# A change to a kernel

A Trainium2 kernel in raw Bass for eight cores. Each change is traced through the code before it is run; then its result is given, and at the end why.

## The inputs

From the reference program:

~~~python
D_MODEL = 2048
BATCH = 1
SEQ = 16384
DEPTH = 1
MIX_WIDTH = D_MODEL
CONV_WIDTH = D_MODEL // 2
ATTN_WIDTH = MIX_WIDTH - CONV_WIDTH
HEAD_DIM = 64
N_HEADS = ATTN_WIDTH // HEAD_DIM
N_KV_HEADS = 2
GQA_GROUP = N_HEADS // N_KV_HEADS
KV_WIDTH = N_KV_HEADS * HEAD_DIM
CONV_KERNEL = 31
WINDOW = 128
BLOCK = 128
ROPE_THETA = 500000.0
ROTARY_DIM = HEAD_DIM // 4
RMS_EPS = 1e-6
LN_EPS = 1e-5
NEG_INF = -1e30
SPLIT_SIZES = (ATTN_WIDTH, KV_WIDTH, KV_WIDTH, ATTN_WIDTH,
               CONV_WIDTH, CONV_WIDTH, CONV_WIDTH)
IN_COLS = sum(SPLIT_SIZES)
SPLIT_POINTS = tuple(int(v) for v in np.cumsum(SPLIT_SIZES)[:-1])
kernel_name = "hymba_conformer_swa_sink_hybrid"
def setup_inputs(seed: int = 0) -> dict:
    key = jax.random.key(seed)
    ks = jax.random.split(key, 16)
    f32 = jnp.float32
    x = jax.random.normal(ks[0], (BATCH, SEQ, D_MODEL), f32)
    positions = jnp.broadcast_to(jnp.arange(SEQ, dtype=jnp.int32), (BATCH, SEQ))
    pre_norm_g = 1.0 + 0.05 * jax.random.normal(ks[1], (DEPTH, D_MODEL), f32)
    w_in = jax.random.normal(ks[2], (DEPTH, D_MODEL, IN_COLS), f32) * D_MODEL ** -0.5
    b_in = 0.02 * jax.random.normal(ks[3], (DEPTH, IN_COLS), f32)
    sinks = jax.random.normal(ks[4], (DEPTH, N_HEADS), f32)
    w_dw = jax.random.normal(ks[5], (DEPTH, CONV_KERNEL, CONV_WIDTH), f32) * CONV_KERNEL ** -0.5
    b_dw = 0.02 * jax.random.normal(ks[6], (DEPTH, CONV_WIDTH), f32)
    conv_ln_g = 1.0 + 0.05 * jax.random.normal(ks[7], (DEPTH, CONV_WIDTH), f32)
    conv_ln_b = 0.02 * jax.random.normal(ks[8], (DEPTH, CONV_WIDTH), f32)
    w_pw = jax.random.normal(ks[9], (DEPTH, CONV_WIDTH, CONV_WIDTH), f32) * CONV_WIDTH ** -0.5
    b_pw = 0.02 * jax.random.normal(ks[10], (DEPTH, CONV_WIDTH), f32)
    w_out = jax.random.normal(ks[11], (DEPTH, MIX_WIDTH, D_MODEL), f32) * MIX_WIDTH ** -0.5
    b_out = 0.02 * jax.random.normal(ks[12], (DEPTH, D_MODEL), f32)
    post_norm_g = 1.0 + 0.05 * jax.random.normal(ks[13], (DEPTH, D_MODEL), f32)
    return {"x": x, "positions": positions, "pre_norm_g": pre_norm_g, "w_in": w_in, "b_in": b_in,
            "sinks": sinks, "w_dw": w_dw, "b_dw": b_dw, "conv_ln_g": conv_ln_g, "conv_ln_b": conv_ln_b,
            "w_pw": w_pw, "b_pw": b_pw, "w_out": w_out, "b_out": b_out, "post_norm_g": post_norm_g}
~~~

## The kernel

This version passes the check below. Parts that the changes do not touch are left out, as marked.

~~~python
import contextlib
import numpy as np
import concourse.bass as bass
import concourse.mybir as mybir
from concourse.bass_utils import run_bass_kernel_spmd
F32 = mybir.dt.float32
BF16 = mybir.dt.bfloat16
I32 = mybir.dt.int32
U8 = mybir.dt.uint8
U16 = mybir.dt.uint16
ALU = mybir.AluOpType
AF = mybir.ActivationFunctionType
D = 2048
# ... lines 14 to 17 left out
SUP = 1024
# ... lines 19 to 64 left out
def out_steps(s):
    first = [("Y", 0, 0), ("Y", 1, 0), ("Y", 0, 1), ("Y", 1, 1), ("Y", 0, 2), ("Y", 0, 3), ("FIN", 0), ("Y", 1, 2),
             ("Y", 1, 3), ("FIN", 1)]
    if s == 1:
        rest = []
        for j in range(2, 7):
            rest += [("Y", j, n) for n in range(4)] + [("FIN", j)]
        return first + rest + [("LAST", 7)]
# ... lines 73 to 81 stand in the diff
        if st[0] != "Y":
            continue
        if k == 3:
            out.append(("NORM", 1))
        if k in P1_AT:
            t = P1_AT[k]
            if t < 8:
                out.append(("NORM", t + 1))
            if t == 8:
                out.append(("BQ",))
        k += 1
    return out + [("KVW",)]
def build_program():
    nc = bass.Bass("TRN2", target_bir_lowering=False)
    x_ext = nc.dram_tensor("x_ext", [TPC + HALO, D], F32, kind="ExternalInput").ap()
    pos_t = nc.dram_tensor("pos_t", [128, NTIL], I32, kind="ExternalInput").ap()
    w_in = nc.dram_tensor("w_in", [128, 16 * INC], F32, kind="ExternalInput").ap()
    w_out = nc.dram_tensor("w_out", [128, 16 * D], F32, kind="ExternalInput").ap()
    w_pw = nc.dram_tensor("w_pw", [128, 8 * 1024], F32, kind="ExternalInput").ap()
    cpack_d = nc.dram_tensor("cpack", [128, NCP], F32, kind="ExternalInput").ap()
    gpre_d = nc.dram_tensor("gpre_bc", [128, D], F32, kind="ExternalInput").ap()
    gpost_d = nc.dram_tensor("gpost_bc", [128, D], F32, kind="ExternalInput").ap()
    bout_d = nc.dram_tensor("bout_bc", [128, D], F32, kind="ExternalInput").ap()
    bqkv_d = nc.dram_tensor("bqkv_bc", [128, 1280], F32, kind="ExternalInput").ap()
    out_d = nc.dram_tensor("out", [TPC, D], F32, kind="ExternalOutput").ap()
    scr = nc.dram_tensor("scr", [2, 128, HW], BF16, kind="Internal").ap()
    def wv(src, col0, ncols, k0=0, nk=16, kt=16):
        return src[:, col0 * kt + k0 * ncols:col0 * kt + (k0 + nk) * ncols].rearrange("p (k n) -> p k n", n=ncols)
    with contextlib.ExitStack() as stack:
        O_XT = 9216
        O_MIX = O_XT + 36864
        O_WB = O_MIX + 32768
        O_Y = O_WB + 32768
        O_Z = O_Y + 32768
        O_KV = O_Z + 16384
        O_CV = O_KV + 7168
        O_AT = O_CV + 17920
        ARENA = O_AT + 26624
# ... lines 120 to 123 left out
        def mk(off, shape, dt):
            n = int(np.prod(shape))
            nb = n * _esz(dt)
            assert off % 4 == 0 and off + nb <= ARENA, (off, nb)
            ap = arena[:, off:off + nb].bitcast(dt)
            if len(shape) == 2:
                ap = ap.rearrange("p (a b) -> p a b", b=shape[1])
            elif len(shape) == 3:
                ap = ap.rearrange("p (a b c) -> p a b c", b=shape[1], c=shape[2])
            elif len(shape) == 4:
                ap = ap.rearrange("p (a b c d) -> p a b c d", b=shape[1], c=shape[2], d=shape[3])
            return ap
# ... lines 136 to 145 left out
        bp = Bump(0, O_XT)
# ... lines 147 to 167 left out
        XT = [mk(O_XT, [16, 1152], BF16), mk(O_XT, [16, 1024], BF16)]
        MIX = mk(O_MIX, [16, SUP], BF16)
        mixc = [mk(O_MIX + k * 2048, [SUP], BF16) for k in range(16)]
        WQ0 = mk(O_WB, [2, 16, 256], BF16)
        WBUF = [mk(O_WB + i * 16384, [16, 512], BF16) for i in range(2)]
        WHALF = [[mk(O_WB + i * 16384 + h * 8192, [8, 512], BF16) for h in range(2)] for i in range(2)]
        WO = [mk(O_Y + i * 16384, [16, 512], BF16) for i in range(2)]
        KVW = mk(O_Z, [16, 256], BF16)
        kT = mk(O_KV, [2, 1152], BF16)
        V = mk(O_KV + 4608, [9, 2, 64], BF16)
        yT = [[mk(O_Y + c * 4096 + h * 2048, [512], F32) for h in range(2)] for c in range(8)]
# ... lines 179 to 186 left out
        rr_us = [mk(O_CV + o_, [NTIL, 8], F32) for o_ in (2048, 5120)]
# ... lines 188 to 191 left out
        at = Bump(O_CV, O_AT)
        qf = [at([512], F32) for _ in range(2)]
        kvf = [at([256], F32) for _ in range(3)]
        kb2 = [at([2, 2, 64], BF16) for _ in range(3)]
        at0, at1 = Bump(at.p, O_AT), Bump(at.p, O_AT)
        qb = [[a([512], BF16) for _ in range(n)] for a, n in ((at0, 4), (at1, 2))]
        rt1 = [[a([8, 2, 8], F32) for _ in range(2)] for a in (at0, at1)]
        rt2 = [[a([8, 2, 8], F32) for _ in range(2)] for a in (at0, at1)]
        rk1 = [[a([2, 2, 8], F32) for _ in range(2)] for a in (at0, at1)]
        rk2 = [[a([2, 2, 8], F32) for _ in range(2)] for a in (at0, at1)]
        bq = [mk(O_Z + 8192, [1024], F32), mk(O_XT + 32768, [1024], F32)]
# ... lines 203 to 209 stand in the diff
        junk = mk(O_AT + 12288, [D], BF16)
        eb = [mk(O_AT + i * 4096, [8, 128], F32) for i in range(2)]
        pn = [mk(O_AT + 8192 + i * 2048, [8, 128], BF16) for i in range(2)]
        ptb = mk(O_AT + 12288, [8, 128], BF16)
        ptc = [mk(O_AT + o_, [8, 128], BF16) for o_ in (14336, 22528, 24576)]
        ub = [mk(O_AT + 16384 + i * 1408, [352], F32) for i in range(2)]
        vb = [mk(O_AT + 19200 + i * 1408, [352], F32) for i in range(2)]
        ysum = [mk(O_MIX + 24576 + i * 2048, [512], F32) for i in range(2)]
# ... lines 218 to 221 left out
        lnb = Bump(O_AT, ARENA)
# ... lines 223 to 225 left out
        yf = [mk(O_Z, [D], F32), mk(O_Z + 8192, [D], F32), mk(O_AT + 16384, [D], F32)]
        gpost = mk(O_KV + 8192, [D], F32)
        bout = mk(O_KV + 16384, [D], F32)
        xr7 = mk(O_AT, [D], F32)
        zq = [mk(O_XT + i * 2048, [512], F32) for i in range(4)]
        junk_l = mk(O_XT + 8192, [512], F32)
        def sem(name):
            return stack.enter_context(nc.semaphore(name))
        l_gpre, l_pos, l_cpa, l_cpb, l_bkv, l_bq = [sem("l_" + n) for n in ("gpre", "pos", "cpa", "cpb", "bkv", "bq")]
        l_x = [sem("l_x%d" % i) for i in range(5)]
        l_kvw = [sem("l_kvw%d" % i) for i in range(2)]
        l_wq = [sem("l_wq%d" % i) for i in range(4)]
        l_wb = [sem("l_wb%d" % i) for i in range(2)]
        l_wh = [[sem("l_wh%d%d" % (i, h)) for h in range(2)] for i in range(2)]
        l_pw = [sem("l_pw%d" % i) for i in range(2)]
        l_w3 = [sem("l_w3%d" % i) for i in range(2)]
        l_wo = [sem("l_wo%d" % i) for i in range(2)]
        l_gpost, l_bout, l_xr = sem("l_gpost"), sem("l_bout"), sem("l_xr")
# ... lines 244 to 250 stand in the diff
        m_ga, m_val, m_gate, m_cv, m_s, m_o = [sem("m_" + n) for n in ("ga", "val", "gate", "cv", "s", "o")]
        m_gc, m_st, m_pw, m_y = [sem("m_" + n) for n in ("gc", "st", "pw", "y")]
        a_ss, a_rms, a_xt, a_sin, a_kp, a_kt, a_qt = [sem("a_" + n) for n in ("ss", "rms", "xt", "sin", "kp", "kt", "qt")]
        a_ga, a_val, a_tanh, a_ex, a_sink, a_cv, a_sq = [sem("a_" + n) for n in ("ga", "val", "tanh", "ex", "sink", "cv", "sq")]
        a_gc, a_mean, a_sd, a_z, a_ys, a_yr = [sem("a_" + n) for n in ("gc", "mean", "sd", "z", "ys", "yr")]
        v_one, v_id, v_tab, v_gb, v_rcp, v_xn, v_xt = [sem("v_" + n) for n in ("one", "id", "tab", "gb", "rcp", "xn", "xt")]
        v_kf, v_km, v_kr, v_kd, v_v, v_qf, v_qm, v_qb = [sem("v_" + n) for n in ("kf", "km", "kr", "kd", "v", "qf", "qm", "qb")]
        v_const, v_h, v_flag, v_dg = [sem("v_" + n) for n in ("const", "h", "flag", "dg")]
        v_sel, v_add, v_max, v_nm, v_si, v_den, v_rden, v_pm, v_o = [
            sem("v_" + n) for n in ("sel", "add", "max", "nm", "si", "den", "rden", "pm", "o")]
        v_msq, v_var, v_rstd, v_ld, v_lm, v_mix = [sem("v_" + n) for n in ("msq", "var", "rstd", "ld", "lm", "mix")]
        v_y, v_yrc, v_yz, v_zg, v_zo = [sem("v_" + n) for n in ("y", "yrc", "yz", "zg", "zo")]
        g_qm, g_qb, g_pn, g_tail, g_ys, g_qs, g_kvt = [sem("g_" + n) for n in ("qm", "qb", "pn", "tail", "ys", "qs", "kvt")]
# ... lines 264 to 269 left out
        def x_place(i):
            s, n = (0, i) if i < 9 else (1, i - 9)
            slot = n % len(xs[s])
            return s, slot, 16 * (n // len(xs[s]) + 1 + (0 if s == 0 else (2, 2, 2)[slot]))
        bank_of = {}
        def pe_program(e):
# ... lines 276 to 282 left out
            def next_bank(stage, i, by, value):
                b = rot["list"][rot["i"] % len(rot["list"])]
                rot["i"] += 1
                wait_bank(b, stage, i, by, value)
                return b
# ... lines 288 to 293 left out
            def kv_tile(s, j, i, b):
                c0 = xcol(s, j)
                for k in range(16):
# ... lines 297 to 303 left out
                    mm = e.matmul(out=bank[b][:, 0:256], lhsT=XT[s][:, k, c0:c0 + 128], rhs=KVW[:, k, :],
                                  start=(k == 0), stop=(k == 15))
                mm.then_inc(m_kv, 1)
            def k_turn(n, slot, b):
                e.wait_ge(v_kd, n + 1)
                for g in range(2):
                    mm = e.transpose(out=bank_bf[b][:, g * 128:(g + 1) * 128],
                                     in_=kb2[slot][:, g, :, :].rearrange("p a d -> p (a d)"), identity=ident)
                mm.then_inc(m_kt, 1)
            def q_tile(s, g, j, b):
                c0 = xcol(s, j)
                if s == 0:
# ... lines 316 to 322 stand in the diff
                                      rhs=WQ0[:, :, k, :], start=(k == 0), stop=(k == 15))
                    else:
                        mm = e.matmul(out=bank[b], lhsT=XT[s][:, k, c0:c0 + 128], rhs=WBUF[1][:, k, :],
                                      start=(k == 0), stop=(k == 15))
                mm.then_inc(m_q, 1)
            def q_turn(n):
                b = next_bank("qt", n, a_qt, n + 1)
                e.wait_ge(v_qb, 8 + n + 1)
                for t in range(4):
                    mm = e.transpose(out=bank_bf[b][:, t * 128:(t + 1) * 128],
                                     in_=qb[1][n % 2][:, t * 128:(t + 1) * 128], identity=ident)
                mm.then_inc(m_qt, 1)
            def first_half_qkv():
# ... lines 336 to 343 left out
                def step(name, n):
                    if name == "B":
# ... lines 346 to 348 left out
                        e.wait_ge(v_xn, n + 1)
                        wait_bank(bs[0], "xa", n, a_xt, n + 1)
                        wait_bank(bs[1], "xb", n, v_xt, n + 1)
                        xt_tile(xns[0][n % 2], bs, n)
                    elif name in ("Ea", "Eb"):
                        free.append(at_b["B", n][name == "Eb"])
# ... lines 355 to 358 left out
                    elif name == "K1":
                        free.append(at_b["KV", n])
                    elif name == "KT":
                        b = at_b["KT", n] = free.pop(0)
                        wait_bank(b, "kt", n, a_kt, n + 1)
                        k_turn(n, n % 3, b)
                    elif name == "KE":
                        free.append(at_b["KT", n])
                    elif name in ("QA", "QB"):
                        h = int(name == "QB")
                        if h == 0:
                            at_b["Q", n] = free.pop(0)
                            wait_bank(at_b["Q", n], "q", n, v_qf, n + 1)
                        b = at_b["Q", n]
                        c0 = xcol(0, ORDER[n])
                        for k in range(16):
# ... lines 375 to 380 left out
                            mm = e.matmul(out=bank[b][:, h * 256:(h + 1) * 256], lhsT=XT[0][:, k, c0:c0 + 128],
                                          rhs=WQ0[:, h, k, :], start=(k == 0), stop=(k == 15))
                        if h == 1:
                            mm.then_inc(m_q, 1)
                    elif name == "QF":
                        free.append(at_b["Q", n])
# ... lines 387 to 389 left out
                e.wait_ge(l_wb[1], 16)
                for j in range(1, 9):
                    q_tile(0, 1, j, next_bank("q", 7 + j, v_qf, 8 + j))
                    if j < 3:
                        for name, n in step_b[j - 1]:
                            step(name, n)
            def second_half_qkv():
                rot["list"] = list(range(8))
                e.wait_ge(l_wq[0], 32)
                e.wait_ge(l_wq[1], 32)
                for j in range(1, 9):
# ... lines 401 to 419 stand in the diff
                        e.wait_ge(l_wb[c // 4], (16, 32)[c // 4] + s * (32, 80)[c // 4])
                    for t2 in range(2):
                        b = next_bank("ga", 16 * s + 2 * c + t2, a_ga, 16 * s + 2 * c + t2 + 1)
                        c0 = xcol(s, 1) + t2 * 512
                        for k in range(16):
                            mm = e.matmul(out=bank[b], lhsT=WBUF[c // 4][:, k, (c % 4) * 128:(c % 4 + 1) * 128],
# ... lines 426 to 432 stand in the diff
                wbuf, o = WBUF[(c // 2) % 2], (c % 2) * 256
                bv = next_bank("val", i, a_val, i + 1)
                for k in range(16):
                    if gi == 0 and c % 2 == 0:
                        if c < 4 and k == 0:
                            e.wait_ge(l_wb[c // 2], (32, 48)[c // 2] + s * (32, 80)[c // 2])
                        if c >= 4 and k % 8 == 0:
                            e.wait_ge(l_wh[c // 2 % 2][k // 8], 16 + s * (32, 16)[c // 2 % 2])
                    mm = e.matmul(out=bank[bv][:, 0:n], lhsT=wbuf[:, k, o:o + 128], rhs=XT[s][:, k, st:st + n],
                                  start=(k == 0), stop=(k == 15))
                mm.then_inc(m_val, 1)
                bg = next_bank("gate", i, a_tanh, i + 1)
                for k in range(16):
                    mm = e.matmul(out=bank[bg][:, 0:n], lhsT=wbuf[:, k, o + 128:o + 256], rhs=XT[s][:, k, st:st + n],
                                  start=(k == 0), stop=(k == 15))
                mm.then_inc(m_gate, 1)
            def conv_taps(s, c, t2):
                by = next_bank("cv", 16 * s + 2 * c + t2, a_cv, 16 * s + 2 * c + t2 + 1)
                if t2 == 0:
                    e.wait_ge(v_dg, 8 * s + c + 1)
                    e.wait_ge(l_rs, 64 * (8 * s + c + 1))
# ... lines 454 to 459 left out
            def scores(s, u):
                g, j = units[u]
                if u == 0:
                    e.wait_ge(a_kt, (9, 17)[s])
# ... lines 464 to 467 left out
                for t in range(4):
                    for eh in range(2):
# ... lines 470 to 472 left out
                        mm = e.matmul(out=bank[b][:, (t % 2) * 256:(t % 2) * 256 + 256],
                                      lhsT=MIX[64 * eh:64 * eh + 64, 4 * g + t, (j - 1) * 128:j * 128],
# ... lines 475 to 477 left out
            def values(s, u):
# ... lines 479 to 482 left out
                for kb in range(2):
                    kt = j - 1 + kb
                    e.wait_ge(v_pm, 2 * (16 * s + u) + kb + 1)
                    for eh in range(2):
                        for dq in range(2):
                            q4 = eh * 2 + dq
                            mm = e.matmul(out=bank[OB][32 * q4:32 * q4 + 32, :], lhsT=V[:, kt, g, 32 * dq:32 * dq + 32],
# ... lines 490 to 497 left out
            def conv_gates(s, c):
                for t2 in range(2):
                    b = next_bank("gc", 16 * s + 2 * c + t2, a_gc, 16 * s + 2 * c + t2 + 1)
                    c0 = xcol(s, 1) + t2 * 512
                    for k in range(16):
                        if t2 == 0 and c == 0 and k % 8 == 0:
                            e.wait_ge(l_wh[0][k // 8], 32 + 32 * s)
                        if t2 == 0 and c == 4 and k == 0:
                            e.wait_ge(l_wb[1], 64 + 80 * s)
                        mm = e.matmul(out=bank[b], lhsT=WBUF[c // 4][:, k, (c % 4) * 128:(c % 4 + 1) * 128],
                                      rhs=XT[s][:, k, c0:c0 + 512], start=(k == 0), stop=(k == 15))
# ... lines 509 to 546 left out
            def pointwise(s):
                for c2 in range(8):
                    if c2 % 4 == 0:
                        e.wait_ge(l_pw[c2 // 4], 16 * (s + 1))
                    for t2 in range(2):
                        b = next_bank("pw", 16 * s + 2 * c2 + t2, v_mix, 16 * s + 2 * c2 + t2 + 1)
# ... lines 553 to 558 left out
            def out_projection(s):
                at_y = 0
                met = set()
                for st in out_steps(s):
                    if st[0] in ("Y", "LAST"):
                        for n in ([st[2]] if st[0] == "Y" else range(4)):
# ... lines 565 to 572 left out
                            b = next_bank("y", 32 * s + at_y - 1, v_y, 32 * s + at_y)
                            for k in range(16):
                                if n < 2 and n not in met:
                                    e.wait_ge(l_wo[n], 16 * (s + 1))
                                if n == 2 and n not in met:
                                    e.wait_ge(l_wb[1], 80 + 80 * s)
# ... lines 579 to 583 left out
                                mm = e.matmul(out=bank[b], lhsT=MIX[:, k, j * 128:(j + 1) * 128], rhs=rhs[:, k, :],
# ... lines 585 to 592 left out
                glu_attention(s)
                layer_norm(s)
                pointwise(s)
                out_projection(s)
        def act_program(e):
            def sum_squares(i):
                s, slot, landed = x_place(i)
                sm = smp[(i if s == 0 else i - 9) % 4]
# ... lines 601 to 612 stand in the diff
                c0 = xcol(s, j)
                e.wait_ge(m_xt, 2 * i + 1)
                e.copy(out=XT[s][:, 0:8, c0:c0 + 128],
                       in_=bank_bf[bank_of["xa", i]].rearrange("p (k n) -> p k n", n=128)).then_inc(a_xt, 1)
            def k_pass(i, slot):
                e.wait_ge(v_kf, i + 1)
                e.copy(out=kb2[slot][:, :, 0, 16:64],
                       in_=kvf[slot][:, 0:128].rearrange("p (h d) -> p h d", d=64)[:, :, 16:64]).then_inc(a_kp, 1)
            def k_copy(i, j):
                e.wait_ge(m_kt, i + 1)
                e.copy(out=kT[:, :, j * 128:(j + 1) * 128],
                       in_=bank_bf[bank_of["kt", i]][:, 0:256].rearrange("p (g n) -> p g n", n=128)).then_inc(a_kt, 1)
            def q_copy(n):
                g, j = units[n]
                e.wait_ge(m_qt, n + 1)
                e.copy(out=MIX[:, 4 * g:4 * g + 4, (j - 1) * 128:j * 128],
                       in_=bank_bf[bank_of["qt", n]][:, 0:512].rearrange("p (t n) -> p t n", n=128)).then_inc(a_qt, 1)
            def first_half_qkv():
                def step(name, n):
# ... lines 632 to 641 left out
                        k_pass(n, n % 3)
                    elif name == "KE":
                        k_copy(n, ORDER[n])
                e.wait_ge(v_one, 1)
                e.activation(out=smp[3][:, 0:1], in_=onesr[:, 0:1], func=AF.Sqrt)
                for name, n in step_a:
                    step(name, n)
                for part in step_b:
# ... lines 650 to 669 stand in the diff
                        if s == 0:
                            e.wait_ge(v_qf, 16)
                        else:
                            e.wait_ge(l_out[1], 16 * 3)
                    for t2 in range(2):
                        i = 16 * s + 2 * c + t2
                        e.wait_ge(m_ga, i + 1)
# ... lines 677 to 683 stand in the diff
                    e.wait_ge(v_nm, w + 1)
                    if w >= 2:
                        e.wait_ge(g_pn, w - 1)
                for h in range(4 * part, 4 * part + 4):
                    e.activation(out=eu[:, h, :], in_=SV[:, h, 0, :], func=AF.Exp, scale=0.125, bias=st["nm"][:, h:h + 1],
                                 accum_out=st["rsum"][:, h:h + 1]).then_inc(a_ex, 1)
                if part == 1:
                    e.wait_ge(v_si, w + 1)
# ... lines 692 to 712 left out
            def conv_out(s, c, t2):
# ... lines 714 to 720 left out
                e.activation(out=qsum[t2] if c == 0 else sq[t2], in_=yT[c][t2], func=AF.Square).then_inc(a_sq, 1)
# ... lines 722 to 759 left out
            def out_projection(s):
                at_y = fins = 0
                for st in out_steps(s):
                    if st[0] == "Y":
                        at_y += 1
                    elif st[0] == "FIN":
# ... lines 766 to 768 left out
                        sm = smb[2 + j % 2]
                        e.wait_ge(v_y, 32 * s + at_y)
                        e.activation(out=MIX[:, :, j * 128:(j + 1) * 128],
                                     in_=yf[Y_OF[s][j]].rearrange("p (k n) -> p k n", n=128), func=AF.Square,
                                     accum_out=sm[:, 0:1]).then_inc(a_ys, 1)
                        e.wait_ge(a_ys, i + 1)
                        e.activation(out=sm[:, 1:2], in_=sm[:, 0:1], func=AF.Sqrt, scale=1.0 / D, bias=RMS_EPS).then_inc(a_yr, 1)
                    elif st[0] == "NORM":
                        sum_squares(8 + st[1])
                    elif st[0] == "LAST":
                        sm = smb[2 + st[1] % 2]
                        for n in range(4):
# ... lines 781 to 783 left out
                            e.activation(out=junk_l, in_=yf[1][:, n * 512:(n + 1) * 512], func=AF.Square,
                                         accum_out=sml[:, n:n + 1]).then_inc(a_ys, 1)
                        e.wait_ge(v_zo, 1)
                        e.activation(out=sm[:, 1:2], in_=sm[:, 0:1], func=AF.Sqrt, scale=1.0 / D, bias=RMS_EPS).then_inc(a_yr, 1)
# ... lines 788 to 792 left out
                attention_gates(s)
                glu_attention(s)
                layer_norm(s)
                out_projection(s)
        def dve_program(e):
            def x_norm(i):
                s, slot, _ = x_place(i)
                n = i if s == 0 else i - 9
                rsb = smp[n % 4][:, 1:2]
# ... lines 802 to 809 stand in the diff
                c0 = xcol(s, j)
                e.tensor_copy(out=XT[s][:, 8:16, c0:c0 + 128],
                              in_=bank_bf[bank_of["xb", i]].rearrange("p (k n) -> p k n", n=128)
                              )._wait_ge(m_xt, 2 * i + 2).then_inc(v_xt, 1)
            def angles(j, H):
                return [cs[:, j, o:o + 8].unsqueeze(1).unsqueeze(1).broadcast_to([128, H, 2, 8]) for o in (0, 8)]
            def k_bias(s, i, slot):
                if i >= 3:
                    e.wait_ge(a_kp, i - 2)
                    e.wait_ge(m_kt, i - 2)
                e.tensor_tensor(out=kvf[slot], in0=bank[bank_of["kv", i]][:, 0:256], in1=bkv[s],
                                op=ALU.add)._wait_ge(m_kv, i + 1).then_inc(v_kf, 1)
            def k_rope(s, i, j, slot, p):
                cos, sin = angles(8 * s + j, 2)
                u = kvf[slot][:, 0:128].rearrange("p (h d) -> p h d", d=64)[:, :, 0:16].rearrange("p h (t e) -> p h t e", e=8)
                a1, a2, dst = rk1[s][p], rk2[s][p], kb2[slot][:, :, 0, :]
# ... lines 826 to 830 left out
            def k_twice(i, j, slot):
                e.wait_ge(a_kp, i + 1)
                e.tensor_copy(out=kb2[slot][:, :, 1, :], in_=kb2[slot][:, :, 0, :])._wait_ge(v_kr, 2 * i + 2).then_inc(v_kd, 1)
                e.tensor_copy(out=V[:, j, :, :], in_=kvf[slot][:, 128:256].rearrange("p (h d) -> p h d", d=64)).then_inc(v_v, 1)
            def q_bias(s, m):
                g = m // 8 % 2
                if 2 <= m < 10:
                    e.wait_ge(g_qb, m - 1)
                e.tensor_tensor(out=qf[m % 2], in0=bank[bank_of["q", m]], in1=bq[s][:, g * 512:(g + 1) * 512],
                                op=ALU.add)._wait_ge(m_q, m + 1).then_inc(v_qf, 1)
            def q_rope(s, m, j):
                cos, sin = angles(8 * s + j, 8)
                src = qf[m % 2].rearrange("p (h d) -> p h d", d=64)
                slot = m % len(qb[s])
                dst = qb[s][slot].rearrange("p (h d) -> p h d", d=64)
                u = src[:, :, 0:16].rearrange("p h (t e) -> p h t e", e=8)
                a1, a2 = rt1[s][m % 2], rt2[s][m % 2]
                e.tensor_tensor(out=a1, in0=u, in1=cos, op=ALU.mult)._wait_ge(v_qf, m + 1).then_inc(v_qm, 1)
                e.tensor_tensor(out=a2, in0=u, in1=sin, op=ALU.mult).then_inc(v_qm, 1)
                if s == 0:
                    e.wait_ge(l_q[j % 4], 16 * (m // 4))
                elif m >= 18:
                    e.wait_ge(m_qt, m - 17)
                e.tensor_tensor(out=dst[:, :, 0:8], in0=a1[:, :, 0, :], in1=a2[:, :, 1, :],
                                op=ALU.subtract)._wait_ge(v_qm, 2 * (m - 8) + 2)
                e.tensor_tensor(out=dst[:, :, 8:16], in0=a1[:, :, 1, :], in1=a2[:, :, 0, :], op=ALU.add)
                e.tensor_copy(out=dst[:, :, 16:64], in_=src[:, :, 16:64]).then_inc(v_qb, 1)
# ... lines 858 to 877 left out
            def first_half_qkv():
                def step(name, n):
# ... lines 880 to 893 left out
                    elif name == "QF":
                        if n == 0:
                            e.wait_ge(l_bq, 16)
                        q_bias(0, n)
# ... lines 898 to 908 left out
                                op0=ALU.mult).then_inc(v_const, 1)
                e.tensor_scalar(out=nsink, in0=cp(C_SINK, C_SINK + 16), scalar1=-1.0, scalar2=None,
                                op0=ALU.mult).then_inc(v_const, 1)
                for j in range(1, 9):
                    q_bias(0, 7 + j)
                    q_rope(0, 7 + j, j)
                    if j < 3:
                        for name, n in step_b[j - 1]:
                            step(name, n)
# ... lines 918 to 926 stand in the diff
                for j in range(1, 9):
# ... lines 928 to 936 stand in the diff
                e.copy_predicated(out=SV[:, :, 0, :], mask=msel, data=SV[:, :, 1, :])._wait_ge(m_s, w + 1).then_inc(v_sel, 1)
                if s == 0 and j == 1:
                    e.tensor_tensor(out=SV[:, :, 0, :], in0=SV[:, :, 0, :],
                                    in1=cp(C_MADD, C_MADD + 128).unsqueeze(1).broadcast_to([128, 8, 128]),
                                    op=ALU.add)._wait_ge(v_sel, w + 1).then_inc(v_add, 1)
                    e.wait_ge(v_add, g + 1)
                e.tensor_reduce(out=st["nmx"], in_=SV[:, :, 0, :], axis=mybir.AxisListType.X, op=ALU.max,
                                negate=True)._wait_ge(v_sel, w + 1).then_inc(v_max, 1)
# ... lines 945 to 958 left out
            def gate_values(s, u):
# ... lines 960 to 963 left out
                e.tensor_tensor(out=MIX[:, 4 * g:4 * g + 4, (j - 1) * 128:j * 128],
# ... lines 965 to 1046 left out
            def y_bias(s, i, j, n):
# ... lines 1048 to 1051 left out
                if s == 0 and b == 2:
                    e.wait_ge(v_xn, 17)
                e.tensor_tensor(out=yf[b][:, n * 512:(n + 1) * 512], in0=bank[bank_of["y", i]],
                                in1=bout[:, n * 512:(n + 1) * 512], op=ALU.add)._wait_ge(m_y, i + 1).then_inc(v_y, 1)
            def out_projection(s):
                at_y = fins = 0
                e.wait_ge(l_bout, 16 * (s + 1))
                for st in out_steps(s):
                    if st[0] == "Y":
# ... lines 1061 to 1076 left out
                    elif st[0] == "LAST":
                        j = st[1]
                        sm = smb[2 + j % 2]
# ... lines 1080 to 1084 left out
                        e.tensor_reduce(out=sm[:, 0:1], in_=sml[:, 0:4], axis=mybir.AxisListType.X,
                                        op=ALU.add)._wait_ge(a_ys, 15 + 4).then_inc(v_zo, 1)
                        e.reciprocal(out=sm[:, 1:2], in_=sm[:, 1:2])._wait_ge(a_yr, 16).then_inc(v_yrc, 1)
                        e.wait_ge(l_xr, 16)
                        e.wait_ge(v_yrc, 16)
                        for n in range(4):
                            e.scalar_tensor_tensor(out=zq[n], in0=zq[n], scalar=sm[:, 1:2], in1=xr7[:, n * 512:(n + 1) * 512],
# ... lines 1092 to 1101 left out
        def pool_program(e):
            def q_rope(m, j):
                cos, sin = [cs[:, j, o:o + 8].unsqueeze(1).unsqueeze(1).broadcast_to([128, 8, 2, 8]) for o in (0, 8)]
                src = qf[m % 2].rearrange("p (h d) -> p h d", d=64)
                dst = qb[0][m % 4].rearrange("p (h d) -> p h d", d=64)
                u = src[:, :, 0:16].rearrange("p h (t e) -> p h t e", e=8)
                a1, a2 = rt1[0][m % 2], rt2[0][m % 2]
                e.tensor_tensor(out=a1, in0=u, in1=cos, op=ALU.mult)._wait_ge(v_qf, m + 1).then_inc(g_qm, 1)
                e.tensor_tensor(out=a2, in0=u, in1=sin, op=ALU.mult).then_inc(g_qm, 1)
                if m >= 4:
                    e.wait_ge(l_q[j % 4], 16 * (m // 4))
                e.tensor_tensor(out=dst[:, :, 0:8], in0=a1[:, :, 0, :], in1=a2[:, :, 1, :],
                                op=ALU.subtract)._wait_ge(g_qm, 2 * m + 2)
                e.tensor_tensor(out=dst[:, :, 8:16], in0=a1[:, :, 1, :], in1=a2[:, :, 0, :], op=ALU.add)
                e.tensor_copy(out=dst[:, :, 16:64], in_=src[:, :, 16:64]).then_inc(g_qb, 1)
            def load(to, src, col0, done, ncols=512, k0=0, nk=16, kt=16):
                e.dma_start(out=to, in_=wv(src, col0, ncols, k0, nk, kt)).then_inc(done, 16)
            def first_half_qkv():
# ... lines 1120 to 1124 left out
                for name, n in step_a:
                    if name == "QR":
                        if n == 0:
                            e.wait_ge(a_sin, 2)
                        q_rope(n, ORDER[n])
                        if n == 3:
                            load(WBUF[1], w_in, 512, l_wb[1])
                e.wait_ge(m_q, 8)
            def attention_gates(s):
                if s == 1:
                    e.wait_ge(m_q, 24)
                load(WBUF[0], w_in, 1280, l_wb[0])
                e.wait_ge(m_q, 16 + 16 * s)
                load(WBUF[1], w_in, 1792, l_wb[1])
                e.wait_ge(m_ga, 16 * s + 8)
                load(WBUF[0], w_in, 2304, l_wb[0])
                e.wait_ge(m_ga, 16 * s + 16)
                load(WBUF[1], w_in, 2304 + 512, l_wb[1])
# ... lines 1143 to 1159 left out
            def glu_attention(s):
# ... lines 1161 to 1178 left out
                e.wait_ge(l_rs, 64 * 8 * (s + 1))
                load(WBUF[1], w_in, 4864, l_wb[1])
                conv_sums(s, 7, 0)
                conv_sums(s, 7, 1)
                if s == 0:
                    e.tensor_copy(out=kvt[:, 0:2, :], in_=kT[:, :, 1024:1152])._wait_ge(a_kt, 9).then_inc(g_kvt, 1)
                    e.tensor_copy(out=kvt[:, 2, :].rearrange("p (g d) -> p g d", d=64), in_=V[:, 8, :, :]
                                  )._wait_ge(v_v, 9).then_inc(g_kvt, 1)
            def output_weights(s):
# ... lines 1188 to 1194 left out
                load(WBUF[1], w_out, 1024, l_wb[1])
# ... lines 1196 to 1198 left out
            def out_projection(s):
                at_y = fins = 0
                for st in out_steps(s):
                    if st[0] == "Y":
                        at_y += 1
                    elif st[0] == "FIN":
                        j = st[1]
                        i = 8 * s + fins
                        fins += 1
                        r_out = s * SUP + j * 128
                        if fins == 1:
                            e.wait_ge(l_cp, 16 * (8, 15)[s])
                        e.wait_ge(v_yz, i + 1)
                        e.dma_start(out=out_d[r_out:r_out + 128, :], in_=yf[Y_OF[s][j]],
# ... lines 1213 to 1219 stand in the diff
                        e.wait_ge(m_y, 32 * s + at_y)
                        load(WBUF[1], w_in, 512, l_wb[1])
                    elif st[0] == "KVW":
                        e.wait_ge(l_out[0], 16 * STORES[0])
                        load(KVW, w_in, 1024, l_kvw[0], 256)
            for s in range(NSUP):
                if s == 0:
                    first_half_qkv()
# ... lines 1228 to 1231 left out
        def sp_program(e):
            def x_load(i, j):
                s, slot, _ = x_place(i)
                row = s * SUP + j * 128
                e.dma_start(out=xs[s][slot], in_=x_ext[row:row + 128, :]).then_inc(l_x[slot], 16)
            def q_turn(m, j, ready, value):
                e.wait_ge(ready, value)
                g = m // 8 % 2
                e.dma_start(out=MIX[:, 4 * g:4 * g + 4, (j - 1) * 128:j * 128], in_=qb[0][m % 4],
                            transpose=True).then_inc(l_q[j % 4], 16)
            def first_half_qkv():
                e.dma_start(out=grow[0:1, :], in_=gpre_d[0:1, :]).then_inc(l_gpre, 16)
                x_load(0, ORDER[0])
                e.dma_start(out=pos_i, in_=pos_t).then_inc(l_pos, 16)
                e.dma_start(out=cpa, in_=cpack_d[:, 0:NCA]).then_inc(l_cpa, 16)
                x_load(1, ORDER[1])
                x_load(2, ORDER[2])
                e.dma_start(out=bkv[0], in_=bqkv_d[:, 1024:1280]).then_inc(l_bkv, 16)
                x_load(3, ORDER[3])
                e.wait_ge(l_wq[2], 16)
                x_load(4, ORDER[4])
                e.dma_start(out=bq[0], in_=bqkv_d[:, 0:1024]).then_inc(l_bq, 16)
                for name, n in step_a:
                    if name == "N":
                        if n + 5 < 9:
                            e.wait_ge(v_xn, n + 1)
                            x_load(n + 5, ORDER[n + 5])
                        if n == 3:
                            e.dma_start(out=cpb, in_=cpack_d[:, NCA:NCP]).then_inc(l_cpb, 16)
                    elif name == "QT":
                        q_turn(n, ORDER[n], g_qb, n + 1)
                for j in range(1, 9):
                    q_turn(7 + j, j, v_qb, j)
# ... lines 1265 to 1273 left out
            def glu_attention(s):
                for c in range(8):
# ... lines 1276 to 1282 left out
                    if w >= 2:
                        e.wait_ge(l_rs, 64 * (w - 1))
# ... lines 1285 to 1288 left out
                    for i in range(4):
                        e.dma_start(out=rs[32 * i:32 * (i + 1), :, 0:HW - i],
                                    in_=scr[c % 2].rearrange("(g p) n -> p g n", p=32)[:, :, i:HW]).then_inc(l_rs, 16)
                    weights_turn(s, 2 * c + 1)
                    if c < (NJ if s + 1 < NSUP else NJ - 1):
                        r0 = s * SUP + c * 128
                        e.dma_start(out=out_d[r0:r0 + 128, :], in_=x_ext[r0 + HALO:r0 + HALO + 128, :]).then_inc(l_cp, 16)
            def out_projection(s):
# ... lines 1297 to 1300 left out
                if s == 0:
                    e.wait_ge(l_wb[1], 80)
                    e.dma_start(out=gp, in_=gpre_d).then_inc(l_gpre, 16)
                    e.wait_ge(a_z, 16)
                    e.wait_ge(g_kvt, 2)
                    for t in range(1, 4):
                        x_load(8 + t, t)
                else:
                    e.wait_ge(a_z, 32)
                    r_in = s * SUP + HALO + 7 * 128
                    e.dma_start(out=xr7, in_=x_ext[r_in:r_in + 128, :]).then_inc(l_xr, 16)
                for st in out_steps(s):
# ... lines 1313 to 1323 stand in the diff
                        r_out = s * SUP + j * 128
                        for n in range(4):
                            e.wait_ge(v_zo, n + 2)
                            e.dma_start(out=out_d[r_out:r_out + 128, n * 512:(n + 1) * 512], in_=zq[n]).then_inc(l_outq[n], 16)
            for s in range(NSUP):
                if s == 0:
                    first_half_qkv()
                else:
                    second_half_qkv()
# ... lines 1333 to 1346 left out
def _host_inputs(x, positions, pre_norm_g, w_in, b_in, sinks, w_dw, b_dw, conv_ln_g, conv_ln_b,
                 w_pw, b_pw, w_out, b_out, post_norm_g):
    f32 = np.float32
    x2 = np.asarray(x, f32).reshape(SEQ, D)
# ... lines 1351 to 1359 left out
    def chunks(w, sizes):
        kt = w.shape[0] // 128
        parts, c0 = [], 0
        for n in sizes:
            parts.append(w[:, c0:c0 + n].reshape(kt, 128, n).transpose(1, 0, 2).reshape(128, kt * n))
# ... lines 1365 to 1371 left out
    gpre = bc(np.asarray(pre_norm_g)[0], D)
    gpost = bc(np.asarray(post_norm_g)[0], D)
    boutb = bc(np.asarray(b_out)[0], D)
# ... lines 1375 to 1401 left out
    for c in range(NCORES):
        t0 = c * TPC
        xe = np.zeros((TPC + HALO, D), f32)
# ... lines 1405 to 1415 left out
        in_maps.append({
# ... lines 1417 to 1421 left out
def kernel(**inputs):
# ... lines 1423 to 1428 left out
    return out.reshape(1, SEQ, D)
~~~

## The check

Each version is built for the chip and then run in the instruction-level simulator with its race detector on. The run must end, and the outputs must be finite and agree with the reference within bounds. A version can fail by a data race, a semaphore race, a deadlock, NaN or inf, wrong values, a read of memory that it has not written, or a refusal by the build. The simulator fills memory that was never written with NaN and refuses most reads of bytes that still belong to an earlier tile. The race detector takes semaphore waits and drains, with what follows from them, as order. Queue order serves between TensorE's matmuls and transposes, except in the row-tile case below; on another engine it does not order a compute instruction's write after an earlier compute instruction's read, whatever the distance. It also counts as data races, when nothing orders them, two engines on one PSUM bank and 32-partition quadrant, reads included; two matmuls from different row tiles of one tiling mode into one bank and quadrant; and two Pool instructions in which different Q7 cores both read or both write the same 16 partitions, the cores being counted from each operand's start partition. A wait on an engine's compute instruction covers its earlier compute instructions. Most reads of SBUF or PSUM bytes last written under another tensor's name are refused, padding included.

## Change 1, to the kernel above

~~~diff
--- before.py
+++ after.py
@@ -73,9 +73,11 @@
     rest = []
     for j in range(2, 5):
         rest += [("Y", j, n) for n in range(4)] + [("FIN", j)]
-    rest += [("Y", 5, 3), ("Y", 5, 2), ("Y", 6, 3), ("Y", 7, 3), ("WQ0",), ("Y", 6, 2), ("Y", 7, 2), ("WQ1",)]
+    rest += [("Y", 5, 3), ("Y", 5, 2), ("Y", 6, 3), ("Y", 7, 3), ("WQ0",), ("Y", 6, 2), ("Y", 7, 2)]
     for j in (5, 6, 7):
         rest += [("Y", j, 0), ("Y", j, 1), ("FIN", j)]
+        if j == 6:
+            rest.append(("WQ1",))
     out, k = [], 0
     for st in first + rest:
         out.append(st)
@@ -203,7 +205,9 @@
         bkv = [mk(O_Z + 12288, [256], F32), at1([256], F32)]
         xs = [[mk(O_Y + i * 8192, [D], F32) for i in range(3)] + [mk(O_MIX + 16384 + i * 8192, [D], F32) for i in range(2)],
               [mk(O_AT + 8192, [D], F32), mk(O_KV, [D], F32), mk(O_AT, [D], F32)]]
-        xns = [[mk(O_Y + 24576 + i * 4096, [D], BF16) for i in range(2)], [mk(O_XT + 32768, [D], BF16)]]
+        xns = [[mk(O_Y + 24576 + i * 4096, [D], BF16) for i in range(2)],
+               [mk(o_, [D], BF16) for o_ in (O_AT + 8192, O_KV, O_AT)]]
+        junk1 = mk(O_XT + 32768, [D], BF16)
         gp = mk(O_AT + 16384, [D], F32)
         grow = mk(O_AT, [D], F32)
         onesr = mk(O_AT + 8192, [128], F32)
@@ -244,7 +248,7 @@
         l_q = [sem("l_q%d" % i) for i in range(4)]
         l_pt = [sem("l_pt%d" % i) for i in range(2)]
         l_scr = [sem("l_scr%d" % i) for i in range(2)]
-        l_rs, l_cp, l_xt = sem("l_rs"), sem("l_cp"), sem("l_xt")
+        l_rs, l_cp, l_xt = sem("l_rs"), sem("l_cp"), [sem("l_xt%d" % i) for i in range(3)]
         l_out = [sem("l_out%d" % i) for i in range(3)]
         l_outq = [sem("l_outq%d" % i) for i in range(4)]
         m_gb, m_xt, m_kv, m_kt, m_q, m_qt = [sem("m_" + n) for n in ("gb", "xt", "kv", "kt", "q", "qt")]
@@ -316,7 +320,7 @@
                     e.wait_ge(a_xt, j)
                     e.wait_ge(v_xt, j)
                 else:
-                    e.wait_ge(l_xt, 16 * j)
+                    e.wait_ge(l_xt[(j - 1) % 3], 16 * ((j - 1) // 3 + 1))
                 for k in range(16):
                     if g == 0:
                         mm = e.matmul(out=bank[b].rearrange("p (h n) -> p h n", h=2), lhsT=XT[s][:, k, c0:c0 + 128],
@@ -401,19 +405,16 @@
                     q_tile(1, 0, j, next_bank("q", 15 + j, v_qf, 16 + j))
                     if j > 1:
                         q_turn(j - 2)
+                e.wait_ge(l_wb[1], 96)
+                for j in range(1, 9):
+                    q_tile(1, 1, j, next_bank("q", 23 + j, v_qf, 24 + j))
+                    q_turn(6 + j)
                 for j in range(1, 9):
                     kv_tile(1, j, 8 + j, next_bank("kv", 8 + j, v_kf, 9 + j))
                     if j == 1:
-                        q_turn(7)
+                        q_turn(15)
                     else:
                         k_turn(7 + j, (j - 2) % 3, next_bank("kt", 7 + j, a_kt, 8 + j))
-                e.wait_ge(l_wb[1], 96)
-                for j in range(1, 9):
-                    q_tile(1, 1, j, next_bank("q", 23 + j, v_qf, 24 + j))
-                    if j == 1:
-                        k_turn(16, 7 % 3, next_bank("kt", 16, a_kt, 17))
-                    else:
-                        q_turn(8 + j - 2)
             def attention_gates(s):
                 for c in range(8):
                     if c % 4 == 0:
@@ -426,7 +427,7 @@
                                           rhs=XT[s][:, k, c0:c0 + 512], start=(k == 0), stop=(k == 15))
                         mm.then_inc(m_ga, 1)
                         if s == 1 and c == 0 and t2 == 0:
-                            q_turn(15)
+                            k_turn(16, 7 % 3, next_bank("kt", 16, a_kt, 17))
             def glu_group(s, c, gi):
                 st, h0, n = GRP[s][gi]
                 i = 24 * s + 3 * c + gi
@@ -601,12 +602,8 @@
                 e.wait_ge(l_x[slot], landed)
                 if i == 9:
                     e.wait_ge(m_gc, 16)
-                if i <= 9:
-                    e.activation(out=junk if s == 0 else xns[1][0], in_=xs[s][slot], func=AF.Square,
-                                 accum_out=sm[:, 0:1]).then_inc(a_ss, 1)
-                else:
-                    e.activation(out=MIX[:, :, 0:128], in_=xs[s][slot].rearrange("p (k n) -> p k n", n=128), func=AF.Square,
-                                 accum_out=sm[:, 0:1]).then_inc(a_ss, 1)
+                e.activation(out=junk if s == 0 else junk1, in_=xs[s][slot], func=AF.Square,
+                             accum_out=sm[:, 0:1]).then_inc(a_ss, 1)
                 e.wait_ge(a_ss, i + 1)
                 e.activation(out=sm[:, 1:2], in_=sm[:, 0:1], func=AF.Sqrt, scale=1.0 / D, bias=RMS_EPS).then_inc(a_rms, 1)
             def xt_copy(s, j, i):
@@ -650,20 +647,18 @@
                     for name, n in part:
                         step(name, n)
             def second_half_qkv():
-                for n in range(7):
+                for n in range(15):
                     q_copy(n)
                 e.wait_ge(g_kvt, 2)
-                e.wait_ge(v_xn, 17)
+                for k in range(3):
+                    e.wait_ge(l_xt[k], 16 * (3, 3, 2)[k])
                 e.copy(out=kT[:, :, 0:128], in_=kvt[:, 0:2, :])
                 for j in range(1, 9):
                     k_pass(8 + j, (j - 1) % 3)
                     if j == 1:
-                        q_copy(7)
+                        q_copy(15)
                     else:
                         k_copy(7 + j, j - 1)
-                k_copy(16, 8)
-                for n in range(8, 15):
-                    q_copy(n)
             def attention_gates(s):
                 for c in range(8):
                     if c == 4:
@@ -677,7 +672,7 @@
                         e.activation(out=GA[:, c, t2 * 512:(t2 + 1) * 512], in_=bank[bank_of["ga", i]], func=AF.Silu,
                                      bias=cp(C_BGA + c, C_BGA + c + 1)).then_inc(a_ga, 1)
                         if s == 1 and c == 0 and t2 == 0:
-                            q_copy(15)
+                            k_copy(16, 8)
             def exps(s, u, part):
                 w, st, eu = 16 * s + u, ast[u % 3], eb[u % 2]
                 if part == 0:
@@ -802,8 +797,6 @@
                 e.reciprocal(out=rsb, in_=rsb)._wait_ge(a_rms, i + 1).then_inc(v_rcp, 1)
                 if s == 0 and i >= 2:
                     e.wait_ge(m_xt, 2 * (i - 1))
-                if i > 9:
-                    e.wait_ge(l_xt, 16 * (i - 9))
                 e.scalar_tensor_tensor(out=xns[s][n % len(xns[s])], in0=xs[s][slot], scalar=rsb, in1=gp, op0=ALU.mult,
                                        op1=ALU.mult)._wait_ge(v_rcp, i + 1).then_inc(v_xn, 1)
             def xt_copy(s, j, i):
@@ -918,9 +911,12 @@
             def second_half_qkv():
                 e.wait_ge(l_bq, 32)
                 e.wait_ge(v_yz, 8)
-                for j in range(1, 9):
-                    q_bias(1, 15 + j)
-                    q_rope(1, 15 + j, j)
+                for k in range(3):
+                    e.wait_ge(l_xt[k], 16 * (3, 3, 2)[k])
+                for g in range(2):
+                    for j in range(1, 9):
+                        q_bias(1, 15 + 8 * g + j)
+                        q_rope(1, 15 + 8 * g + j, j)
                 e.tensor_copy(out=V[:, 0, :, :], in_=kvt[:, 2, :].rearrange("p (g d) -> p g d", d=64)
                               )._wait_ge(g_kvt, 2).then_inc(v_v, 1)
                 e.wait_ge(l_bkv, 32)
@@ -928,9 +924,6 @@
                     k_bias(1, 8 + j, (j - 1) % 3)
                     k_rope(1, 8 + j, j, (j - 1) % 3, (j - 1) % 2)
                     k_twice(8 + j, j, (j - 1) % 3)
-                for j in range(1, 9):
-                    q_bias(1, 23 + j)
-                    q_rope(1, 23 + j, j)
             def select_max(s, u):
                 g, j = units[u]
                 w, st = 16 * s + u, ast[u % 3]
@@ -1213,7 +1206,8 @@
                                     accum_op=ALU.add).then_inc(l_out[Y_OF[s][j]], 16)
                     elif st[0] == "WQ0":
                         e.wait_ge(m_y, 32 * s + at_y)
-                        e.wait_ge(l_xt, 128)
+                        for k in range(3):
+                            e.wait_ge(l_xt[k], 16 * (3, 3, 2)[k])
                         for h in range(2):
                             load(mk(O_WB + h * 8192, [16, 256], BF16), w_in, 256 * h, l_wq[h], 256)
                     elif st[0] == "WQ1":
@@ -1313,11 +1307,14 @@
                     if st[0] == "NORM":
                         t = st[1]
                         e.wait_ge(v_xn, 8 + t + 1)
-                        e.dma_start(out=XT[1][:, :, (t - 1) * 128:t * 128], in_=xns[1][0], transpose=True).then_inc(l_xt, 16)
-                        if t < 6:
-                            x_load(8 + t + 3, t + 3)
+                        e.dma_start(out=XT[1][:, :, (t - 1) * 128:t * 128], in_=xns[1][(t - 1) % 3],
+                                    transpose=True).then_inc(l_xt[(t - 1) % 3], 16)
+                        if 2 <= t < 7:
+                            e.wait_ge(l_xt[(t - 2) % 3], 16 * ((t - 2) // 3 + 1))
+                            x_load(8 + t + 2, t + 2)
                     elif st[0] == "BQ":
-                        e.wait_ge(l_xt, 128)
+                        for k in range(3):
+                            e.wait_ge(l_xt[k], 16 * (3, 3, 2)[k])
                         e.dma_start(out=bq[1], in_=bqkv_d[:, 0:1024]).then_inc(l_bq, 16)
                     elif st[0] == "LAST":
                         j = st[1]
~~~

### Trace

1. The hunks in order.
- `out_steps`: WQ1 moves from after ("Y",7,2) to after ("FIN",6).
- `xns[1]` becomes three bf16 tiles at the starts of the `xs[1]` slots; `junk1` takes O_XT+32768.
- `l_xt` becomes three semaphores, and `q_tile` waits follow.
- PE second half: the g=1 queries move before keys/values; `k_turn(16)` moves behind the first gate group.
- ACT: squares go to `junk1`; `q_copy` and `k_copy` are reordered likewise.
- DVE: `x_norm` loses its `l_xt` wait; the second half gains three and is reordered.
- Pool WQ0 and SP NORM/BQ use the list. SP loads tile t+2 after the transpose of t-1.

2. WQ1. Does moving it break a count or a reader? It is not a Y step, so k, P1_AT and bank order stay. Its `e.wait_ge(m_y, 32 * s + at_y)` now has a larger `at_y`, still past ("Y",7,2), the last n=2 read of `WBUF[1]`. `l_wb[1]` goes 80 to 96; PE waits 96, and gates in s=1 wait 32+80=112, the next load. Pool reaches WQ1 after `v_yz` for tile 6, which needs nothing from the second half. It closes.

3. Addresses. O_XT=9216, O_MIX=46080, O_WB=78848, O_Y=111616, O_Z=144384, O_KV=160768, O_CV=167936, O_AT=185856. The transpose sources 194048, 160768 and 185856 are multiples of 32. Each `xns[1]` tile is the lower 4096 bytes of its 8192-byte slot. The dtype is bf16, and source shape and destination are as before, so the DMA transpose stays legal on SP.

4. In-place `x_norm`. Element i is read at byte 4i and written at byte 2i. Can a write strike an unread input? The write address is never ahead of the read address. The instruction has two tensor inputs (`xs`, `gp`), which the Trainium skill's VectorE page gives as excluding the split-half 2-port reading for tensor-tensor work, since the second port carries the second tensor. One ascending stream remains, with writes trailing reads, so no element is lost. ACT's read of the slot precedes it through `a_ss`, `a_rms`, `v_rcp`.

5. Slot reuse, run by hand. Tile t has slot (t-1)%3.
- t=1: wait v_xn 10, transpose from slot 0 on `l_xt[0]`; no load. Tiles 1 to 3 were loaded earlier.
- t=2: transpose from slot 1, wait `l_xt[0]`>=16, then `x_load(12, 4)`. n=3, slot 0: the slot just freed.
- t=5: transpose from slot 1, wait `l_xt[0]`>=32 (tile 4), load tile 7 into slot 0.
- t=6: transpose from slot 2, wait `l_xt[1]`>=32 (tile 5), load tile 8 into slot 1.
- t=7, 8: transposes only.

The overwrite comes after the whole transpose landed and after `v_xn`. The removed `l_xt` wait in `x_norm` is thereby replaced: its write follows `l_x`, which follows the SP wait.

6. Semaphore sharing. Could two transposes be in flight on one `l_xt[k]`? Tile t+3's transpose needs its data; that load follows a wait for tile t's full count. So no. Final counts: slot 0 has tiles 1,4,7, slot 1 has 2,5,8, slot 2 has 3,6, that is 48, 48, 32, matching (3,3,2). PE for j=8 waits `l_xt[1]`>=48. Several transposes may now overlap, but all go from SP's one stream.

7. `junk1` occupies the bytes of `bq[1]` and of the tail of `XT[0]`; `XT[1]` ends at +32768. The first write follows `m_gc` 16, the wait that the old i=9 write there used. Successive writes are separated by the `a_ss` wait. The `bq[1]` load follows v_xn 17, hence a_ss 17. Closed.

8. `smp` reuse: ACT for tile t rewrites the entry of tile t-4. Tile t's load follows v_xn of tile t-2, so DVE's read is over. For the early ones `m_gc` 16 stands far behind first-half norms.

9. `O_KV` sharing. `xns[1][1]` lies over `kT`. ACT's `kT[:, :, 0:128]` copy now waits all three `l_xt`, and every `k_copy` is later. `qf[0]` covers the last 1024 bytes of slot 1; DVE writes it after the same three waits. V is written later still. `gp` and `yf[2]` begin at O_AT+16384, above the slots.

10. Query order. PE emits q 16..23 with turns 0..6, q 24..31 with turns 7..14, then turn 15 after the first kv tile. `q_turn(n)` needs v_qb n+9, which is DVE m=16+n. DVE m=24 needs m_q 25 and m_qt 7; both are earlier on PE. m=31 needs m_qt 14, turn 13, issued after q 30. ACT's `q_copy(0..14)` frees the turn banks, and `q_copy(15)` follows `k_pass(9)`, which needs only v_kf 10. Is there a cycle? None appears.
For `qf[m%2]`, q_rope(m-1) waits v_qf m, covering q_rope(m-2) across the 23/24 seam.

11. Keys. `k_bias(12)` needs a_kp 10 and m_kt 10; ACT `k_pass(9)` and PE `k_turn(9)` (after kv tile j=2) supply them. ACT at j=8 does `k_pass(16)` and `k_copy(15,7)`; then comes the first gate copy, then `k_copy(16,8)`. PE issues the first gate group, then `k_turn(16, 1)`, waiting v_kd 17, which depends on `k_pass(16)`, already ahead. `scores` waits a_kt 17.
KVW shares O_Z with yf[0]; its reads precede the gates on PE. Pool's `m_q` 24 and 32 waits still end WQ0's and WBUF[1]'s readers.

12. Hidden lines (the kv_tile waits, the rest of SP's second half, the transposes around `ptb`) are not printed; nothing shown contradicts them. Two extra semaphores stay under the 256 on the core, of which some are reserved.

13. Forecast: no fault was found on any schedule. The riskiest new access is the normalised tile written over its own input and then read by a transpose while later loads reuse the slot; `e.wait_ge(l_xt[(t - 2) % 3], 16 * ((t - 2) // 3 + 1))` closes the reuse, and the three `l_xt` waits before `kT` and `qf` close the rest. The version should pass.

Verdict before the run: it passes the check (chance of passing: 82 in 100).

### Result

The version passed the check. It also gave the right result on a Trainium2 chip.

## Why change 1 passed

A near version failed with a semaphore race:

~~~text
SemaphoreRace: SP (I-10508) waits for semaphore $142 l_xt >= 16, which can be met by SP (I-10505) (incremented it to 16) and also by SP (I-10507) (incremented it to 32): on hardware the wait may pass after either.
~~~

From that version to this one (the hunks that bear on the fault; 4 others are left out):

~~~diff
--- before.py
+++ after.py
@@ -249,5 +249,5 @@
         l_pt = [sem("l_pt%d" % i) for i in range(2)]
         l_scr = [sem("l_scr%d" % i) for i in range(2)]
-        l_rs, l_cp, l_xt = sem("l_rs"), sem("l_cp"), sem("l_xt")
+        l_rs, l_cp, l_xt = sem("l_rs"), sem("l_cp"), [sem("l_xt%d" % i) for i in range(3)]
         l_out = [sem("l_out%d" % i) for i in range(3)]
         l_outq = [sem("l_outq%d" % i) for i in range(4)]
@@ -1305,10 +1308,12 @@
                         t = st[1]
                         e.wait_ge(v_xn, 8 + t + 1)
-                        e.dma_start(out=XT[1][:, :, (t - 1) * 128:t * 128], in_=xns[1][(t - 1) % 3], transpose=True).then_inc(l_xt, 16)
+                        e.dma_start(out=XT[1][:, :, (t - 1) * 128:t * 128], in_=xns[1][(t - 1) % 3],
+                                    transpose=True).then_inc(l_xt[(t - 1) % 3], 16)
                         if 2 <= t < 7:
-                            e.wait_ge(l_xt, 16 * (t - 1))
+                            e.wait_ge(l_xt[(t - 2) % 3], 16 * ((t - 2) // 3 + 1))
                             x_load(8 + t + 2, t + 2)
                     elif st[0] == "BQ":
-                        e.wait_ge(l_xt, 128)
+                        for k in range(3):
+                            e.wait_ge(l_xt[k], 16 * (3, 3, 2)[k])
                         e.dma_start(out=bq[1], in_=bqkv_d[:, 0:1024]).then_inc(l_bq, 16)
                     elif st[0] == "LAST":
~~~

In the near version one `l_xt` served every transpose. The SP code at t=2 had issued two of them, and its wait for 16, meant for the first, guards `x_load(12, 4)`, which refills the first tile's slot. The message says I-10508's wait for 16 "can be met by SP (I-10505)" or by "SP (I-10507)". Of SP's waits on `l_xt` only the one at t=2 asks for 16, and the first two transposes raise the count to 16 and 32, so these are the t=1 transpose (I-10505), the t=2 transpose (I-10507) and the wait after them (I-10508).

The Trainium skill's DMA page gives the matching chip rule: the 16 counts engines that finish independently, so two DMAs in flight on one semaphore can fill a count together. The load could then overwrite slot 0 before the t=1 transpose had finished reading it. The near version on a chip: not run.

This version increments `l_xt[(t - 1) % 3]` and waits on `l_xt[(t - 2) % 3]`. At t=2 the wait on `l_xt[0]` for 16 can be met by tile 1 alone. Tile 4, next on `l_xt[0]`, needs `v_xn`, hence its load, which SP issues only after that wait. So no semaphore has two transposes in flight. The totals 48, 48 and 32 match `16 * (3, 3, 2)[k]`. PE's waits come after `l_wq`, whose loads Pool issues after all three totals.

The trace in hindsight. The forecast was right. Step 6 decided it, with step 5's run of the slots: tile t+3's transpose depends on a load that follows a wait for tile t's full count. Step 13 names slot reuse as the risk and quotes the deciding wait, though it does not say that one shared count would have failed. The recounts hold: addresses, 48/48/32, `l_wb[1]` 80, 96 and 112, the turn indices and the 134 printed semaphores. Step 4 carries the page's `tensor_tensor` rule over to `scalar_tensor_tensor`; the chip's right result supports the in-place write there. Step 12 rests on left-out lines, and the pass settles that doubt for the check.

To carry over. When a change lets a second DMA start before the first one's wait, check that each wait meant for one DMA has a count that can come from that DMA alone; a semaphore per buffer slot does this only if a slot's next DMA is ordered after the wait for its previous one or after that previous DMA's completion.
